# A change to a kernel

A Trainium2 kernel in Tile. Each change is traced through the code before it is run; then its result is given, and at the end why.

## The inputs

From the reference program:

~~~python
D_MODEL = 1024
BATCH = 1
SEQ = 512
DEPTH = 2
CTX_LEN = 256
GRID_W = 64
N_MOD = 6
RMS_EPS = 1e-6
NEG_INF = -1e30
D_POOL = D_MODEL // 2
POOL_WINDOWS = (2, 4, 8, 16)
D_POOL_GROUP = D_POOL // len(POOL_WINDOWS)
NA_HEAD_DIM = 64
D_NA = D_MODEL - D_POOL
NA_HEADS = D_NA // NA_HEAD_DIM
WIN_R = 8
WIN_C = 16
D_IN_EVEN = D_POOL + 3 * D_NA
RW_HEAD = 64
RW_HEADS = D_MODEL // RW_HEAD
DECAY_LORA = 64
AAA_LORA = 64
GATE_LORA = 128
GN_EPS = 64e-5
D_FF = 4 * D_MODEL
DEPTH_2 = 1
MLA_HEADS = 8
MLA_NOPE = 64
MLA_ROPE = 32
MLA_V = 64
MLA_Q_LORA = 512
MLA_KV_LORA = 256
DIL_HEADS = 8
DIL_HEAD_DIM = 64
DIL_PATTERNS = ((128, 1), (512, 4), (2048, 16))
DIL_WIDTH = DIL_HEADS * DIL_HEAD_DIM
MIX_WIDTH = MLA_HEADS * MLA_V + DIL_WIDTH
IN_COLS = MLA_Q_LORA + MLA_KV_LORA + MLA_ROPE + 3 * DIL_WIDTH
D_FF_2 = 2816
CONV_WIDTH = 3
ROPE_THETA = 10000.0
EPS = 1e-6
Q_BLOCK = 128
NEG_INF_2 = -1e30
_drawn_inputs = setup_inputs
def setup_inputs(seed=0):
    out = dict(first_inputs(seed))
    for name, value in second_inputs(seed + 1).items():
        if name != "x":
            out[name + "_2"] = value
    return out
def setup_inputs(seed=0):
    import zlib
    import numpy as np
    out = dict(_drawn_inputs(seed))
    spreads = {}
    factors = {'ev_rpb': 8.0,
     'rw_w1': 8.0,
     'rw_w2': 8.0,
     'rw_a0': 4.463,
     'rw_a1': 5.624,
     'rw_a2': 5.61,
     'rw_kk': 3.672,
     'rw_lnb': 8.0,
     'b_ada_2': 3.474,
     'g_mix_norm_2': 8.0,
     'g_q_lat_2': 8.0,
     'g_kv_lat_2': 8.0,
     'g_mla_q_nope_2': 8.0,
     'g_mla_q_pe_2': 8.0,
     'g_mla_k_nope_2': 8.0,
     'g_mla_k_pe_2': 8.0,
     'g_dil_q_2': 8.0,
     'g_dil_k_2': 8.0,
     'g_ffn_norm_2': 4.488,
     'b_conv_2': 8.0}
    for name, (base, spread) in spreads.items():
        noise = np.random.default_rng([zlib.crc32(name.encode()), seed]).standard_normal(out[name].shape)
        drawn = base * np.exp(spread * noise) if base else spread * noise
        out[name] = jnp.asarray(drawn.astype(out[name].dtype))
    for name, factor in factors.items():
        out[name] = (out[name] * factor).astype(out[name].dtype)
    return out
~~~

## The kernel

This version passes the check below. Parts that the changes do not touch are left out, as marked.

~~~python
import itertools
import math
from contextlib import ExitStack
import numpy as np
import concourse.bass as bass
import concourse.tile as tile
from concourse import mybir
F32 = mybir.dt.float32
F32R = mybir.dt.float32r
BF16 = mybir.dt.bfloat16
I32 = mybir.dt.int32
AF = mybir.ActivationFunctionType
ALU = mybir.AluOpType
AX = mybir.AxisListType
PSUM = bass.MemoryType.PSUM
DRAM = bass.MemoryType.DRAM
NX, NC_, D = 512, 256, 1024
NT = NX + NC_
NEG = -1e30
WSTART = (0, 8, 24, 32)
CH = 64
# ... lines 22 to 46 left out
NCOLS = _cols_layout()
CST = {}
def _consts():
    parts = {}
# ... lines 51 to 60 left out
        tt = np.arange(64)
# ... lines 62 to 71 left out
    strict = (s[:, None] < s[None, :]).astype(float)
    incl = (s[:, None] <= s[None, :]).astype(float)
    blk = np.concatenate([strict, incl], 1)
# ... lines 75 to 82 left out
    cols = []
# ... lines 84 to 103 left out
def prep(inp):
# ... lines 105 to 108 left out
    cols = np.zeros((128, NCOLS), np.float32)
    def put(name, arr):
        o, n = COLS[name]
        assert arr.shape == (128, n), (name, arr.shape)
        cols[:, o:o + n] = arr
# ... lines 114 to 132 left out
    one = np.ones(64, np.float32)
# ... lines 134 to 173 left out
    a["pos"] = np.ascontiguousarray(g["positions_2"].reshape(4, 128).T)
    return a
class Split:
    def __init__(self, pool, groups, tag="h", kb=8):
        self.t = {}
        for g, v, n, o in groups:
            self.t[g] = [pool.tile([128, kb, n], F32R, name=f"{tag}_{g}{p}", tag=f"{tag}_{g}{p}") for p in ("hi", "lo")]
    def tok(self, part, g):
# ... lines 182 to 187 stand in the diff
        nc = self.nc
        self.pools, self.side = [], {}
# ... lines 190 to 213 stand in the diff
        self.side[q] = side
        return q
    def const(self, name):
        o, n = CST[name]
        t = self.cp.tile([128, n], F32, name="c_" + name)
        self.nc.sync.dma_start(t, self.p.i["cst"][:, o:o + n])
# ... lines 220 to 452 stand in the diff
        self.stages = stages
        self.side = None
    def tap(self, name, ap):
        if self.dbg is not None and name in self.dbg:
            self.nc.sync.dma_start(self.dbg[name], ap)
    def col(self, name, j=0, n=1):
        o, k = COLS[name]
        return self.cols[:, o + j:o + j + n]
    def cst(self, name):
        o, n = CST[name]
        return self.cstt[:, o:o + n]
    def pt(self, tag, shape=(128, 512)):
        return self.psp[tag].tile(list(shape), F32, name=tag, tag=tag)
    def wload(self, src, n, queue=None):
# ... lines 467 to 469 left out
    def wsplit(self, src, n=2048, eng=None):
# ... lines 471 to 477 left out
    def mm3(self, out, lhs, rhs, first=True, last=True):
        mm = self.nc.tensor.matmul
        mm(out, lhs[0], rhs[0], start=first, stop=False)
        mm(out, lhs[0], rhs[1], start=False, stop=False)
        return mm(out, lhs[1], rhs[0], start=False, stop=last)
# ... lines 483 to 485 left out
    def rsqrt_small(self, v, n, g="", sqrt=True):
        nc = self.nc
        i = self.small.tile([128, n], I32, name="rs_r", tag=f"rs_r{g}")
        t = self.small.tile([128, n], F32, name="rs_t", tag=f"rs_t{g}")
        r = i.bitcast(F32)
        if sqrt:
            nc.scalar.activation(t, v, AF.Sqrt)
            nc.vector.reciprocal(r, t)
        else:
            nc.vector.tensor_scalar(i, v.bitcast(I32), -0.5, float(0x5F3759DF), ALU.mult, ALU.add)
        for _ in range(1 if sqrt else 3):
            nc.vector.scalar_tensor_tensor(t, r, -0.5, r, ALU.mult, ALU.mult)
            nc.vector.tensor_tensor(t, t, v, ALU.mult)
            nc.vector.scalar_tensor_tensor(r, t, 1.5, r, ALU.add, ALU.mult)
        return r
    def bcast(self, r, n, bc=None, ng=1, rb=None):
        nc = self.nc
        nt = n // 128
        rb = rb or self.tmp.tile([128, 4, 128], F32, name="rb", tag="t")
        nc.vector.tensor_copy(rb[:, :nt, :].rearrange("p t (g k) -> p t g k", g=ng),
                              r.rearrange("p (t g) -> p t g", g=ng).unsqueeze(3).to_broadcast([128, nt, ng, 128 // ng]))
        bc = self.pt("st") if bc is None else bc
        for tt in range(nt):
            nc.tensor.matmul(bc[:, tt * 128:(tt + 1) * 128], rb[:, tt, :], self.cst("ident"), start=True, stop=True)
        return bc
# ... lines 511 to 519 left out
        ps = self.pt(f"s{g}")
# ... lines 521 to 524 left out
                nc.tensor.matmul(ps[:, :256], self.cst("one").to_broadcast([128, 128]), sq, start=i == 0, stop=i == len(blocks) - 1)
# ... lines 526 to 539 left out
        for tt in range(2):
            nc.tensor.transpose(ps[:, 256 + tt * 128:384 + tt * 128], acc[:, tt * 128:(tt + 1) * 128], self.cst("ident"))
# ... lines 542 to 545 left out
        return self.bcast(r, 256, ps, rb=self.gt(g).rearrange("p (t k) -> p t k", t=2))
    def modulate(self, blocks, g, bc, acol, scol, hi, lo, f32=None):
# ... lines 548 to 559 left out
    def residual(self, xs, ys, g, bc, gcol, pool=False):
# ... lines 561 to 568 left out
        last = None
# ... lines 570 to 605 left out
        ps = self.pt(self.adatag)
        for v in range(nv):
            for m in range(2):
                nc.tensor.transpose(ps[:, (m * nv + v) * 128:(m * nv + v + 1) * 128], acc[v][:, m * 128:(m + 1) * 128], self.cst("ident"))
# ... lines 610 to 639 left out
        sums = {}
# ... lines 641 to 663 left out
            self.small = E(tc.tile_pool(name="small", bufs=3))
# ... lines 665 to 669 left out
            self.cols = c.tile([128, NCOLS], F32, name="cols")
            nc.sync.dma_start(self.cols, self.i["cols"])
            n = sum(CST["inve"])
            self.cstt = c.tile([128, n], F32, name="cst")
# ... lines 674 to 685 left out
        self.xp = self.tc.alloc_tile_pool(name=self.uniq("xp"), bufs=1, side="right")
# ... lines 687 to 693 left out
    def psum_swap(self, old, **bufs):
        for t in reversed(old):
            self.psp.pop(t).release()
        for t, b in bufs.items():
            self.psp[t] = self.tc.alloc_tile_pool(name="ps_" + t, bufs=b, space=PSUM)
# ... lines 699 to 709 left out
        _, v, n, o = g
# ... lines 711 to 792 left out
        def finish(g):
            gi, v = fine.index(g), g[1]
            if g[0] not in h:
                h[g[0]] = Split(act, [q for q in groups if q[0] == g[0]])
            hs = h[g[0]]
            self.modulate(self.stream(g), gi, bcs.pop(g), lambda i: A2[:, i, v:v + 1],
                          lambda i: self.mod[layer][:, 24 + i, v:v + 1], hs.tok(0, g), hs.tok(1, g))
# ... lines 800 to 868 left out
    def even_mixer(self, act, ap, kv, h):
        tc, nc = self.tc, self.nc
        vd = self.dram.tile([NX, 512], F32, name="v_rows")
# ... lines 872 to 895 left out
        self.side = self.ada_vec("ada0", "adab0", self.vecs01(), range(8, 20), self.mod[0])
        with ExitStack() as ctx:
            E = ctx.enter_context
            p1 = E(tc.tile_pool(name="ev1", bufs=2))
            p2 = E(tc.tile_pool(name="ev2", bufs=2))
# ... lines 901 to 964 left out
    def pool_group(self, p2, gi, ps, n, o, poolw, po):
        nc = self.nc
        W = n + 16
# ... lines 968 to 971 left out
        cur, s0, s1, h = up, 0, W, 0
# ... lines 973 to 984 left out
        ps = self.pt("st")
        nc.tensor.matmul(ps[:, :n], poolw[:, gi * 128:(gi + 1) * 128], t[:, :n], start=True, stop=True)
        nc.scalar.activation(po[:, gi, o:o + n], ps[:, :n], AF.Copy, scale=self.col("psc", gi))
    def attend(self, p2, qt, b, qP, kT, vd, vctx, chi, clo):
        nc = self.nc
        O = self.pt("st")
# ... lines 991 to 995 left out
        for hb in range(4):
# ... lines 997 to 1024 left out
            bi = self.pv(p2, O[:, hb * 128:(hb + 1) * 128], es, [[v[:, h * 64:(h + 1) * 64] for v in vs] for h in (hb * 2, hb * 2 + 1)])
# ... lines 1026 to 1030 left out
        if b is None:
            o = NX + qt * 128
            dst = lambda t: t[:, :, o:o + 128]
            src = O.rearrange("p (k t) -> p k t", k=4)
        else:
            dst = lambda t: t[:, :, :NX].rearrange("p k (r b c) -> p k r b c", r=8, b=4)[:, :, :, b, :]
            src = O.rearrange("p (k r c) -> p k r c", k=4, r=8)
        self.split_sb(dst(chi), dst(clo), src)
    def pv(self, pool, out, es, vs):
# ... lines 1040 to 1042 left out
        for e in es:
            pt = self.pt("b")
            for i in range(n):
                nc.tensor.transpose(pt[:, i * 128:(i + 1) * 128], e[:, i * 128:(i + 1) * 128], self.cst("ident"))
            pT = pool.tile([128, 512], F32, name="pT", tag="pT", bufs=3)
            nc.any.tensor_copy(pT[:, :n * 128], pt[:, :n * 128])
            pTs.append(pT)
        for i in range(n):
            for hh in range(2):
                bi = nc.tensor.matmul(out[hh * 64:(hh + 1) * 64], vs[hh][i], pTs[hh][:, i * 128:(i + 1) * 128], start=i == 0, stop=i == n - 1)
        return bi
    def layer1(self, bcs):
        tc, nc = self.tc, self.nc
        dt = lambda n, shape: self.dram.tile(shape, F32, name=n)
        self.kd, self.kkd = dt("kd", [8, 128, NT]), dt("kkd", [8, 128, NT])
        self.rd, self.vd = dt("rd", [8, 128, NX]), dt("vd", [D, NX])
        self.vt = dt("vt", [2, NT, D])
        self.zd, self.gd = dt("zd", [D, NX]), dt("gd", [D, NX])
        self.sd, self.td = dt("sd", [8, 2, 128, NT]), dt("td", [8, 2, 128, NT])
# ... lines 1062 to 1093 stand in the diff
        self.xp = tc.alloc_tile_pool(name="xp", bufs=1)
        self.x = self.xp.tile([128, 8, NX], F32, name="x")
        nc.sync.dma_start(self.x, xd)
        y = self.y = self.xp.tile([128, 8, NX], F32, name="y")
        gr = (("x", 0, NX, 0),)
        for g, _, n, o in self.halves(gr):
            for m in range(8):
                ps = self.pt("mm")
                for k in range(early, 8):
                    nc.tensor.matmul(ps[:, :n], wcol(m, k), z[:, k, o:o + n], start=k == early, stop=k == 7)
                nc.vector.tensor_tensor(y[:, m, o:o + n], ps[:, :n], yp[:, m, o:o + n], ALU.add)
        wop.release()
        scan.release("right")
        self.wpools(self.wctx)
        with ExitStack() as ctx:
            E = ctx.enter_context
# ... lines 1110 to 1118 left out
    def features(self, A1, bcs, xd):
# ... lines 1120 to 1122 left out
        mp, p2, hp, xxp = pool("l1m", 1), pool("l1f", 2), pool("l1h", 1), pool("l1x", 1)
# ... lines 1124 to 1134 left out
        parts = (("c", 0, NC_), ("x", 0, 255), ("x", 255, 257))
        for gi, (g, (_, o, n)) in enumerate(zip(self.halves(self.groups()), parts)):
# ... lines 1137 to 1149 left out
        self.tmp = pool("tmp", 3)
        self.psum(mm=4, st=3, a=1)
# ... lines 1152 to 1162 left out
        both, xo = self.groups(), (("x", 0, NX, 0),)
# ... lines 1164 to 1205 left out
        pss = [(self.pt("mm"), self.pt("mm")) for _ in both_lora]
        for part in parts:
# ... lines 1208 to 1210 left out
        for (_, _, func), ps in zip(both_lora, pss):
# ... lines 1212 to 1216 left out
        ps = self.pt("mm")
# ... lines 1218 to 1223 left out
        first = lambda j, wname, groups: (self.wsplit(self.i[wname][0]), mix(j, groups))
# ... lines 1225 to 1240 left out
        def evac_k(b, pss):
# ... lines 1242 to 1247 left out
                sq = self.tmp.tile([128, 512], F32, name="sq", tag="t")
# ... lines 1249 to 1255 left out
            for o, n in ((0, NC_), (NC_, NX)):
                bc = self.bcast(r[:, o // 64:(o + n) // 64], n, ng=2)
# ... lines 1258 to 1269 left out
        def values(first):
            w, act = first
            later = lambda: None
            for u in range(4):
                if u:
                    w = self.wsplit(self.i["wv"][u])
                cs = slice(u * 256, (u + 1) * 256)
                pairs = ((NX, 0), (0, NC_), (256, NC_ + 256))
                pss = [self.pt("mm") for _ in pairs]
# ... lines 1279 to 1285 left out
                for ps, (o, r0) in zip(pss, pairs):
# ... lines 1287 to 1290 left out
                    vt = p2.tile([128, NT], F32, name="vt", tag="kblk")[:, :512]
# ... lines 1292 to 1294 left out
                    if o < NX:
                        raw.append(p2.tile([128, NT], F32, name="vraw", tag="rev")[:, :512])
                        nc.scalar.copy(raw[-1], ps)
                later()
                def later(u=u, cs=cs, raw=raw, vts=vts):
                    for r0, vt in vts:
# ... lines 1301 to 1304 left out
                        for k in range(2):
                            r1 = (NC_ if r0 < NC_ else NT + NC_) - (r0 + k * 128 + 128)
                            nc.sync.dma_start(self.vt[1, r1:r1 + 128, cs], t[:, k * 256:(k + 1) * 256])
                    for m in range(2):
                        ps = self.pt("v")
                        for tt in range(4):
                            nc.tensor.transpose(ps[:, tt * 128:(tt + 1) * 128], raw[tt // 2][:, tt % 2 * 256 + m * 128:tt % 2 * 256 + (m + 1) * 128],
                                                self.cst("ident"))
                        t = p2.tile([128, NT], F32, name="vblk", tag="kkblk")[:, :NX]
                        nc.scalar.copy(t, ps)
                        nc.sync.dma_start(self.vd[u * 256 + m * 128:u * 256 + (m + 1) * 128, :], t)
            later()
        wv = first(3, "wv", both)
        for q in (self.tmp, lp, self.wrp, xxp, hp):
            q.release()
# ... lines 1320 to 1326 stand in the diff
        return scan
    def dense(self, ps, n, w, stride, off, act, o=0):
        hi, lo = act
        k1 = hi.shape[1]
        for k in range(k1):
            s = slice(k * stride + off, k * stride + off + 128)
            self.mm3(ps[:, :n], (w[0][:, s], w[1][:, s]), (hi[:, k, o:o + n], lo[:, k, o:o + n]), k == 0, k == k1 - 1)
    def rope_tables(self, p, t1):
# ... lines 1335 to 1339 left out
        nc.sync.dma_start(gn, self.i["grope"].to_broadcast([128, 192]))
# ... lines 1341 to 1348 left out
        rest = 2 * math.pi
# ... lines 1350 to 1361 left out
        for name, o, c0, half in (("qd", 0, 0, 32), ("kd", 64, 0, 32), ("q", 128, 32, 16), ("k", 160, 32, 16)):
# ... lines 1363 to 1374 left out
    def head_sums(self, t2, x, v):
        nc = self.nc
        _, h, c = x.shape
        sq = t2.tile([128, 512], F32, name="sq", tag="sq")[:, :h * c].rearrange("p (h c) -> p h c", h=h)
        nc.scalar.activation(sq, x, AF.Square)
        nc.vector.tensor_reduce(v, sq, AX.X, ALU.add)
    def rope(self, t2, x, tabs, dst):
        nc = self.nc
        sh = list(x.shape)
        half = sh[-1] // 2
# ... lines 1385 to 1393 left out
    def stage2(self, bcs):
# ... lines 1395 to 1397 left out
        with ExitStack() as ctx:
# ... lines 1399 to 1403 left out
            p1 = ctx1.enter_context(tc.tile_pool(name="s2a1", bufs=1))
            qlh, qll = p1.tile([128, 4, NX], F32R, name="qlh"), p1.tile([128, 4, NX], F32R, name="qll")
            kvh, kvl = p1.tile([128, 2, NX], F32R, name="kvh"), p1.tile([128, 2, NX], F32R, name="kvl")
            kt = p1.tile([128, 4, 32], F32, name="kt")
            sc = p1.tile([128, 1], F32, name="scg")
            nc.vector.tensor_scalar(sc, self.col("gq"), 96.0 ** -0.5, None, ALU.mult)
            t2 = ctx1.enter_context(tc.tile_pool(name="s2t", bufs=2))
# ... lines 1411 to 1449 left out
                        nc.tensor.transpose(ps[:, tt * 32:(tt + 1) * 32], kp[:, tt * 128:(tt + 1) * 128], self.cst("ident")[0:32, 0:32])
# ... lines 1451 to 1507 left out
                        nc.tensor.transpose(ps[0:96, tt * 128:(tt + 1) * 128], ys[tt][:, h], self.cst("ident"))
# ... lines 1509 to 1596 left out
        self.psum(mm=6, s0=1, s1=1)
# ... lines 1598 to 1646 left out
        qs = slice(i * 128, (i + 1) * 128)
# ... lines 1648 to 1675 left out
    ins = {k: nc.dram_tensor(f"in_{k}_dram", v.shape, mybir.dt.from_np(v.dtype), kind="ExternalInput").ap() for k, v in arrays.items()}
# ... lines 1677 to 1682 left out
~~~

## The check

Each version is built for the chip and then run in the instruction-level simulator with its race detector on. The run must end, and the outputs must be finite and agree with the reference within bounds. A version can fail by a data race, a semaphore race, a deadlock, NaN or inf, wrong values, a read of memory that it has not written, or a refusal by the build. The simulator fills memory that was never written with NaN and refuses most reads of bytes that still belong to an earlier tile. Tile gives a tile its slot at its first write; tiles of one tag take their slots in the order in which the code first writes them, while other ready work may be reordered; a deadlock over slots is found when the kernel is built.

## Change 1, to the kernel above

~~~diff
--- before.py
+++ after.py
@@ -182,6 +182,7 @@
         return self.t[g[0]][part][:, :, g[3] % NX:g[3] % NX + g[2]]
     def __call__(self, k, g):
         return [self.t[g[0]][p][:, k, g[3] % NX:g[3] % NX + g[2]] for p in (0, 1)]
+PINNED = ("EngineType.PE", "EngineType.DVE", "EngineType.Activation", "EngineType.Pool")
 class Scan:
     def __init__(self, prog):
         self.p, self.nc = prog, prog.nc
@@ -190,24 +191,28 @@
         self.cp = self.pool("sc_c", 1, "right")
         self.sp = self.pool("sc_s", 1, "right")
         self.hp = {0: self.pool("sc_h0", 1, "right")}
-        self.fp = self.pool("sc_f", 1, "right")
+        self.fp = {0: self.pool("sc_f", 1, "right")}
         self.mscan, self.bdiag = self.const("mscan"), self.const("bdiag")
         self.mreset = self.cp.tile([128, NT], BF16, name="mreset")
         nc.vector.memset(self.mreset, 1.0)
         nc.vector.memset(self.mreset[:, ::CH], 0.0)
-        self.P, self.Ld = {}, {}
+        self.P = []
+        for d in range(2):
+            P = self.cp.tile([128, NT // CH, 1 + CH], F32, name=f"P{d}")
+            nc.vector.memset(P[:, :, 0:1], 1.0)
+            self.P.append(P)
+        self.Ld = {}
         self.fixed(0)
         self.al = self.cp.tile([128, 8], F32, name="al")
         self.be = self.cp.tile([128, 8], F32, name="be")
         ka = prog.col("ka", 0, 8)
         nc.vector.tensor_scalar(self.al, ka, 0.5, None, ALU.mult)
         nc.vector.tensor_scalar(self.be, ka, -0.5, 1.0, ALU.mult, ALU.add)
+        self.B = {}
+        self.open = {"E": 0, "G": 0}
     def fixed(self, i):
-        nc = self.nc
-        P = self.P[i] = self.cp.tile([128, 2, NT // CH, 1 + CH], F32, name=f"P{i}")
-        nc.vector.memset(P[:, :, :, 0:1], 1.0)
         Ld = self.Ld[i] = self.cp.tile([128, 32, 32], F32, name=f"Ld{i}")
-        nc.gpsimd.memset(Ld[:, 24:, :], 0.0)
+        self.nc.gpsimd.memset(Ld[:, 24:, :], 0.0)
     def pool(self, name, bufs, side="left"):
         q = self.p.tc.alloc_tile_pool(name=name, bufs=bufs, side=side)
         self.pools.append(q)
@@ -220,233 +225,329 @@
         return t
     def late(self):
         nc = self.nc
-        self.p.psum_swap(("mm", "v"), u=2, z=1, y=1)
+        self.p.psum_swap(("mm", "v"), u=1, z=1, y=1, g=1)
         self.cp = self.pool("sc_c1", 1)
         self.tmp, self.zp = self.pool("tmp", 3), self.pool("sc_z", 3)
-        self.vp, self.xp = self.pool("sc_v", 2), self.pool("sc_x", 1)
+        self.vp, self.xp = self.pool("sc_v", 1), self.pool("sc_x", 1)
         self.hp[1] = self.pool("sc_h1", 1)
+        self.hp[2] = self.pool("sc_h2", 1)
+        self.fp[1] = self.pool("sc_f1", 1)
         self.fixed(1)
         self.T = self.cp.tile([128, 24, 64], F32, name="T")
         for q in (0, 2):
             nc.gpsimd.memset(self.T[q * 32:q * 32 + 32, :, 32:64], 0.0)
-    def interleave(self, work, steps, first=0):
-        for k, i in enumerate(work):
-            g = steps[first + k * (len(steps) - first) // len(work)]
-            self.p.tc.add_manual_dep(i, g.name, mybir.DependencyInfo(mybir.DependencyClass.NoSync, mybir.DependencyReason.DATA), reason="interleave")
+        cur = nc.cur_bb
+        self.mark = len(cur.bb.instructions)
+    def pin(self):
+        traced = self.nc.cur_bb.bb.instructions
+        last = {}
+        for i in traced[self.mark:]:
+            if str(i.engine) not in PINNED:
+                continue
+            if i.engine in last:
+                self.p.tc.add_manual_dep(i, last[i.engine], mybir.DependencyInfo(mybir.DependencyClass.NoSync, mybir.DependencyReason.DATA),
+                                         reason="order")
+            last[i.engine] = i.name
     def drop(self, q):
         q.release()
         self.pools.remove(q)
     def release(self, side):
         for q in [q for q in reversed(self.pools) if self.side[q] == side]:
             self.drop(q)
-    def front(self, blk):
+    order = staticmethod(lambda d, t: ((slice(0, NT), t),) if d == 0 else
+                         ((slice(0, NC_), t[:, NC_ - 1::-1]), (slice(NC_, NT), t[:, :NC_ - 1:-1])))
+    def elements(self, blk):
         nc = self.nc
         C0 = math.exp(-0.5)
         NP, NPC = NT // CH, NC_ // CH
+        dr1 = slice(64, 128)
+        v3 = lambda t: t.rearrange("p (c t) -> p c t", t=CH)
+        fp, P = self.fp[0], self.P
+        b = self.B[blk] = {}
+        def load(name, n, src, own=True):
+            q = self.fp[blk % 2] if own else fp
+            t = q.tile([128, n], F32, name=name, tag=name)
+            nc.sync.dma_start(t, src)
+            return t
+        def loads():
+            b["k"], b["kk"] = load("kin", NT, self.p.kd[blk]), load("kkin", NT, self.p.kkd[blk])
+            b["sg", 0], b["ta", 0] = load("sg", NT, self.p.sd[blk, 0], False), load("ta", NT, self.p.td[blk, 0], False)
+            b["r"] = load("rin", NX, self.p.rd[blk])
+            b["brk"] = fp.tile([128, 128], F32, name="brk", tag="brk")
+            nc.gpsimd.tensor_scalar(b["brk"], self.bdiag, self.p.col("rk", blk), None, ALU.mult)
+            b["bon"] = self.p.pt("a")
+            b["PC"] = self.hp[blk % 3].tile([128, 2, NP], F32, name="PC", tag="PC")
+        def decay(d):
+            def go():
+                if d:
+                    b["sg", 1], b["ta", 1] = load("sg", NT, self.p.sd[blk, 1], False), load("ta", NT, self.p.td[blk, 1], False)
+                s, ta = b["sg", d], b["ta", d]
+                cs = b["cs", d] = self.fp[min(blk, d)].tile([128, NT], F32, name="cs", tag="cs")
+                nc.vector.tensor_tensor_scan(cs, self.mreset, s, 0.0, ALU.mult, ALU.add)
+                nc.scalar.activation(P[d][:, :, 1:], v3(cs), AF.Exp, scale=-C0)
+                nc.scalar.activation(cs, cs, AF.Exp, scale=C0)
+                bk = b["bk", d] = fp.tile([128, NP, 3, CH], F32, name="bk", tag=f"bk{d}")
+                nc.scalar.activation(bk[:, :, 1, :], v3(ta), AF.Identity, scale=self.al[:, blk:blk + 1], bias=self.be[:, blk:blk + 1])
+                for o, t in self.order(d, b["kk"]):
+                    nc.vector.scalar_tensor_tensor(ta[:, o], ta[:, o], 1.0, t, ALU.add, ALU.mult)
+                nc.vector.tensor_copy(b["PC"][:, d], P[d][:, :, CH])
+            return go
+        def keys(d):
+            def go():
+                bk, cs = b["bk", d], b["cs", d]
+                f = bk[:, :, 1, :]
+                for o, t in self.order(d, b["k"]):
+                    c = slice(o.start // CH, o.stop // CH)
+                    nc.gpsimd.tensor_tensor(f[:, c], f[:, c], v3(t), ALU.mult)
+                nc.vector.tensor_tensor(bk[:, :, 0, :], v3(b["ta", d]), v3(cs), ALU.mult)
+                nc.scalar.copy(bk[dr1, :, 2, :], bk[dr1, :, 0, :])
+                pr = b["pr", d] = self.fp[min(blk, 1)].tile([128, NX], F32, name="prod", tag="prod" if blk else "sg")
+                r = b["r"]
+                nc.gpsimd.tensor_tensor(v3(pr), v3(r if d == 0 else r[:, ::-1]), f[:, NPC:], ALU.mult)
+            return go
+        def bonus(d):
+            def go():
+                bk, cs, pr = b["bk", d], b["cs", d], b["pr", d]
+                nc.vector.tensor_tensor(bk[:, :, 1, :], bk[:, :, 1, :], v3(cs), ALU.mult)
+                nc.tensor.matmul(b["bon"], b["brk"], pr if d == 0 else pr[:, ::-1], start=d == 0, stop=d == 1)
+                if d:
+                    vb = b["vb"] = (self.fp[1] if blk else self.hp[0]).tile([128, NX], F32, name="vb", tag="vb", bufs=3 if blk else 1)
+                    nc.scalar.copy(vb, b["bon"])
+            return go
+        return [loads] + [f(d) for d in range(2) for f in (decay, keys, bonus)]
+    def grams(self, blk):
+        nc = self.nc
+        NP, NPC = NT // CH, NC_ // CH
         ident = self.p.cst("ident")
-        fp, hp, P, Ld = self.fp, self.hp[blk % 2], self.P[blk % 2], self.Ld[blk % 2]
         dr = (slice(0, 64), slice(64, 128))
         v3 = lambda t: t.rearrange("p (c t) -> p c t", t=CH)
-        def load(name, n, src, bufs=None):
-            t = fp.tile([128, n], F32, name=name, tag=name, bufs=bufs)
-            nc.sync.dma_start(t, src)
-            return t
-        k, kk, r = load("kin", NT, self.p.kd[blk]), load("kkin", NT, self.p.kkd[blk]), load("rin", NX, self.p.rd[blk])
-        order = (lambda t: ((slice(0, NT), t),),
-                 lambda t: ((slice(0, NC_), t[:, NC_ - 1::-1]), (slice(NC_, NT), t[:, :NC_ - 1:-1])))
-        brk = hp.tile([128, 128], F32, name="brk")
-        nc.gpsimd.tensor_scalar(brk, self.bdiag, self.p.col("rk", blk), None, ALU.mult)
-        bon = self.p.pt("a")
-        TW, A = [], []
-        for d in range(2):
-            s, ta = load("sg", NT, self.p.sd[blk, d]), load("ta", NT, self.p.td[blk, d])
-            cs = fp.tile([128, NT], F32, name="cs", tag="cs")
-            nc.vector.tensor_tensor_scan(cs, self.mreset, s, 0.0, ALU.mult, ALU.add)
-            nc.scalar.activation(P[:, d, :, 1:], v3(cs), AF.Exp, scale=-C0)
-            nc.scalar.activation(cs, cs, AF.Exp, scale=C0)
-            bk = fp.tile([128, NP, 3, CH], F32, name="bk", tag="bk", bufs=2)
-            f = bk[:, :, 1, :]
-            nc.scalar.activation(f, v3(ta), AF.Identity, scale=self.al[:, blk:blk + 1], bias=self.be[:, blk:blk + 1])
-            for o, t in order[d](kk):
-                nc.vector.scalar_tensor_tensor(ta[:, o], ta[:, o], 1.0, t, ALU.add, ALU.mult)
-            for o, t in order[d](k):
-                c = slice(o.start // CH, o.stop // CH)
-                nc.vector.tensor_tensor(f[:, c], f[:, c], v3(t), ALU.mult)
-            pr = fp.tile([128, NX], F32, name="prod", tag="sg")
-            nc.vector.tensor_tensor(v3(pr), v3(r if d == 0 else r[:, ::-1]), f[:, NPC:], ALU.mult)
-            nc.tensor.matmul(bon, brk, pr if d == 0 else pr[:, ::-1], start=d == 0, stop=d == 1)
-            nc.vector.tensor_tensor(bk[:, :, 0, :], v3(ta), v3(cs), ALU.mult)
-            nc.vector.tensor_tensor(f, f, v3(cs), ALU.mult)
-            nc.scalar.copy(bk[dr[1], :, 2, :], bk[dr[1], :, 0, :])
-            ac, al = hp.tile([128, NPC, 1, CH], F32, name=f"ac{d}"), hp.tile([128, NP - NPC, 2, CH], F32, name=f"al{d}")
-            ks = (kk[:, :NC_], kk[:, NC_:]) if d == 0 else (kk[:, NC_ - 1::-1], kk[:, :NC_ - 1:-1])
-            for t, x, ps in ((ac, ks[0], slice(0, NPC)), (al, ks[1], slice(NPC, NP))):
-                nc.vector.scalar_tensor_tensor(t[:, :, 0, :], v3(x), -0.5, P[:, d, ps, :CH], ALU.mult, ALU.mult)
-            nc.vector.tensor_tensor(al[:, :, 1, :], v3(r if d == 0 else r[:, ::-1]), P[:, d, NPC:, 1:], ALU.mult)
-            tw = [hp.tile([128, 8 if i else 4, 2, 3 if i else 2, CH], F32, name=f"tw{d}{i}") for i in range(2)]
-            side = lambda h, c: bk[dr[h], c, h:h + 2, :].rearrange("p a t -> p (a t)")
-            for g in range(3):
-                na, t = (2, tw[1][:, g * 4 - 4:g * 4]) if g else (1, tw[0])
-                pss = [self.p.pt("a")[:, :4 * na * CH].rearrange("p (c a t) -> p c a t", c=4, a=na) for h in range(2)]
+        b, Ld = self.B[blk], self.Ld[blk % 2]
+        na = (1, 2, 2)
+        def piece(d, g):
+            def go():
+                hp = self.hp[blk % 3 if g == 2 else blk % 2]
+                kk, r, P = b["kk"], b["r"], self.P[d]
+                al = b["al", d, g] = hp.tile([128, 4, na[g], CH], F32, name="al", tag=f"al{d}{g}")
+                if d == 0:
+                    kt = kk[:, g * 256:g * 256 + 256]
+                    rt = r[:, g * 256 - 256:g * 256]
+                else:
+                    kt = kk[:, NC_ - 1::-1] if g == 0 else kk[:, ::-1][:, g * 256 - 256:g * 256]
+                    rt = r[:, ::-1][:, g * 256 - 256:g * 256]
+                ps = slice(g * 4, g * 4 + 4)
+                nc.vector.scalar_tensor_tensor(al[:, :, 0, :], v3(kt), -0.5, P[:, ps, :CH], ALU.mult, ALU.mult)
+                if g:
+                    nc.vector.tensor_tensor(al[:, :, 1, :], v3(rt), P[:, ps, 1:], ALU.mult)
+                tw = b["tw", d, g] = hp.tile([128, 4, 2, 1 + na[g], CH], F32, name="tw", tag=f"tw{d}{g}")
+                bk = b["bk", d]
+                side = lambda h, c: bk[dr[h], c, h:h + 2, :].rearrange("p a t -> p (a t)")
+                pss = [self.p.pt("a")[:, :4 * na[g] * CH].rearrange("p (c a t) -> p c a t", c=4, a=na[g]) for h in range(2)]
                 for c in range(4):
                     for h in range(2):
-                        rhs = al[dr[h], (g - 1) * 4 + c] if g else ac[dr[h], c]
-                        nc.tensor.matmul(pss[h][:, c], side(h, g * 4 + c), rhs.rearrange("p a t -> p (a t)"), start=True, stop=True)
+                        nc.tensor.matmul(pss[h][:, c], side(h, g * 4 + c), al[dr[h], c].rearrange("p a t -> p (a t)"), start=True, stop=True)
                 for h in range(2):
-                    mask = self.mscan.rearrange("p (a t) -> p a t", a=2)[:, :na].unsqueeze(1).to_broadcast([128, 4, na, CH])
-                    nc.vector.tensor_tensor(t[:, :, h, :na, :], pss[h], mask, ALU.mult)
-                if g == 1:
-                    continue
-                n, c0 = (8, 4) if g else (4, 0)
-                pts = [self.p.pt("a") for h in range(2)]
-                for c in range(n):
+                    mask = self.mscan.rearrange("p (a t) -> p a t", a=2)[:, :na[g]].unsqueeze(1).to_broadcast([128, 4, na[g], CH])
+                    nc.vector.tensor_tensor(tw[:, :, h, :na[g], :], pss[h], mask, ALU.mult)
+                pt = self.p.pt("a").rearrange("p (c h k) -> p c h k", c=4, h=2)
+                for c in range(4):
                     for h in range(2):
-                        nc.tensor.transpose(pts[h][:, c * 64:(c + 1) * 64], side(h, c0 + c), ident[dr[h], dr[h]])
-                for h in range(2):
-                    nc.scalar.copy(tw[g > 0][:, :, h, na, :], pts[h][:, :n * 64].rearrange("p (c k) -> p c k", k=64))
+                        nc.tensor.transpose(pt[:, c, h], side(h, g * 4 + c), ident[dr[h], dr[h]])
+                nc.scalar.copy(tw[:, :, :, na[g], :], pt)
                 for q in range(4):
                     rows = slice(q * 32, q * 32 + 32)
-                    nc.scalar.copy(Ld[rows, d * NP + c0:d * NP + c0 + n], tw[g > 0][rows, :, q // 2, 0, q % 2 * 32:q % 2 * 32 + 32])
-            TW.append(tw)
-            A.append((ac, al))
-        vb = hp.tile([128, NX], F32, name="vb")
-        nc.scalar.copy(vb, bon)
-        self.now = blk, TW, A, vb
-    def rest(self, z=None):
+                    nc.scalar.copy(Ld[rows, d * NP + g * 4:d * NP + g * 4 + 4], tw[rows, :, q // 2, 0, q % 2 * 32:q % 2 * 32 + 32])
+            return go
+        return [piece(d, g) for g in range(3) for d in range(2)]
+    def solve(self, blk):
+        nc, sp = self.nc, self.sp
+        Ld = self.Ld[blk % 2]
+        b = self.B[blk]
+        def steps(eng, r):
+            M, tmp = b["M"], b["Mt"]
+            for s in r:
+                a = M[:, s + 1:, s:s + 1].to_broadcast([128, 31 - s, s])
+                c = M[:, s:s + 1, :s].to_broadcast([128, 31 - s, s])
+                t = tmp[:, :(31 - s) * s].rearrange("p (a b) -> p a b", b=s)
+                eng.tensor_tensor(t, a, c, ALU.mult)
+                eng.tensor_tensor(M[:, s + 1:, :s], M[:, s + 1:, :s], t, ALU.add)
+        def start():
+            M = b["M"] = sp.tile([128, 32, 32], F32, name="M")
+            b["Mt"] = sp.tile([128, 32 * 32], F32, name="Mt", tag="Mt")
+            nc.vector.transpose(M, Ld.rearrange("p u t -> p t u"))
+        def last():
+            steps(nc.vector, range(21, 31))
+            nc.vector.memset(b["M"].rearrange("p a b -> p (a b)")[:, 0:1024:33], 1.0)
+        def back():
+            M = b["M"]
+            Dd = b["Dd"] = sp.tile([128, 32, 32], F32, name="Dd", tag="Mt")
+            nc.vector.transpose(Dd.rearrange("p u s -> p s u"), M.rearrange("p t s -> p s t"))
+            nc.vector.transpose(Ld.rearrange("p u t -> p t u"), M)
+        return [start, lambda: steps(nc.vector, range(1, 11)), lambda: steps(nc.gpsimd, range(11, 21)), last, back]
+    def fold(self, blk):
         nc = self.nc
         NP, NPC = NT // CH, NC_ // CH
-        blk, TW, A, vb = self.now
-        P, Ld = self.P[blk % 2], self.Ld[blk % 2]
-        rows = slice(blk * 128, (blk + 1) * 128)
         dr = (slice(0, 64), slice(64, 128))
-        T = self.T
-        tw = lambda d, p: TW[d][1][:, p - NPC] if p >= NPC else TW[d][0][:, p]
-        V = self.vp.tile([128, 2, NP, 64], F32, name="V")
-        for d in range(2):
-            for h in range(2):
-                cols = slice(blk * 128 + h * 64, blk * 128 + h * 64 + 64)
-                nc.sync.dma_start(V[dr[1 - h], d], self.p.vt[d, :, cols].rearrange("(c t) k -> t c k", t=CH))
-        sp = self.sp
-        M = sp.tile([128, 32, 32], F32, name="M")
-        tmp = sp.tile([128, 32 * 32], F32, name="Mt", tag="Mt")
-        nc.vector.transpose(M, Ld.rearrange("p u t -> p t u"))
-        for s in range(1, 31):
-            a = M[:, s + 1:, s:s + 1].to_broadcast([128, 31 - s, s])
-            b = M[:, s:s + 1, :s].to_broadcast([128, 31 - s, s])
-            t = tmp[:, :(31 - s) * s].rearrange("p (a b) -> p a b", b=s)
-            nc.gpsimd.tensor_tensor(t, a, b, ALU.mult)
-            nc.gpsimd.tensor_tensor(M[:, s + 1:, :s], M[:, s + 1:, :s], t, ALU.add)
-        nc.gpsimd.memset(M.rearrange("p a b -> p (a b)")[:, 0:1024:33], 1.0)
-        Tt = Ld
-        Dd = sp.tile([128, 32, 32], F32, name="Dd", tag="Mt")
-        nc.vector.transpose(Tt.rearrange("p u t -> p t u"), M)
-        nc.vector.transpose(Dd.rearrange("p u s -> p s u"), M.rearrange("p t s -> p s t"))
-        for q in range(4):
-            r = slice(q * 32, q * 32 + 32)
-            c0 = (q % 2) * 32
-            nc.scalar.copy(T[r, :, c0:c0 + 32], Dd[r, :24, :])
-        F = sp.tile([128, 24, 32], F32, name="F")
-        for d in range(2):
-            us = slice(d * NP, (d + 1) * NP)
-            fps = self.p.pt("f")
-            for p in range(NP):
+        T, Tt = self.T, self.Ld[blk % 2]
+        b = self.B[blk]
+        tw = lambda d, p: b["tw", d, p // 4][:, p % 4]
+        bank = {}
+        def diag(qs):
+            def go():
+                for q in qs:
+                    r = slice(q * 32, q * 32 + 32)
+                    c0 = (q % 2) * 32
+                    nc.scalar.copy(T[r, :, c0:c0 + 32], b["Dd"][r, :24, :])
+            return go
+        def low(d, i):
+            def go():
+                us = slice(d * NP, (d + 1) * NP)
+                if (d, i) == (0, 0):
+                    b["F"] = self.sp.tile([128, 24, 32], F32, name="F")
+                ps, F = self.p.pt("fg"[d]), b["F"]
+                for p in range(NP):
+                    for h in range(2):
+                        u, a, c = d * NP + p, h * 64, h * 64 + 32
+                        lhs, rhs = (tw(d, p)[a:a + 32, h, 0, 32:64], b["Dd"][a:a + 32, u, :]) if i == 0 else (Tt[c:c + 32, u, :], F[c:c + 32, u, :])
+                        nc.tensor.matmul(ps[c:c + 32, p * 32:(p + 1) * 32], lhs, rhs, start=True, stop=True)
                 for h in range(2):
-                    a, b = h * 64, h * 64 + 32
-                    nc.tensor.matmul(fps[b:b + 32, p * 32:(p + 1) * 32], tw(d, p)[a:a + 32, h, 0, 32:64], Dd[a:a + 32, d * NP + p, :],
-                                     start=True, stop=True)
-            for h in range(2):
-                b = h * 64 + 32
-                nc.scalar.copy(F[b:b + 32, us], fps[b:b + 32, :NP * 32].rearrange("p (c k) -> p c k", k=32))
-            tps = self.p.pt("f")
-            for p in range(NP):
-                for h in range(2):
-                    b = h * 64 + 32
-                    nc.tensor.matmul(tps[b:b + 32, p * 32:(p + 1) * 32], Tt[b:b + 32, d * NP + p, :], F[b:b + 32, d * NP + p, :], start=True, stop=True)
-            for h in range(2):
-                b = h * 64 + 32
-                nc.scalar.copy(T[b:b + 32, us, 0:32], tps[b:b + 32, :NP * 32].rearrange("p (c k) -> p c k", k=32))
-        FX = [self.xp.tile([128, 4, 2, 2 if g else 1, CH], F32, name=f"FX{g}") for g in range(3)]
-        for g in range(3):
-            n = 2 if g else 1
-            for c0 in range(0, 4, 4 // n):
-                pp = self.p.pt("f").rearrange("p (c d k) -> p c d k", c=4 // n, d=2)
+                    c = h * 64 + 32
+                    nc.scalar.copy(F[c:c + 32, us] if i == 0 else T[c:c + 32, us, 0:32], ps[c:c + 32, :NP * 32].rearrange("p (c k) -> p c k", k=32))
+            return go
+        def into(g, c0):
+            def go():
+                n = 2 if g else 1
+                if c0 == 0:
+                    b["FX", g] = self.xp.tile([128, 4, 2, n, CH], F32, name="FX", tag=f"FX{g}")
+                FX = b["FX", g]
+                pp = self.p.pt("fg"[c0 // 2]).rearrange("p (c d k) -> p c d k", c=4 // n, d=2)
                 for c in range(4 // n):
                     for d in range(2):
                         for h in range(2):
                             nc.tensor.matmul(pp[dr[h], c, d], T[dr[h], d * NP + g * 4 + c0 + c, :],
                                              tw(d, g * 4 + c0 + c)[dr[h], h, 1:].rearrange("p a k -> p (a k)"), start=True, stop=True)
-                nc.scalar.copy(FX[g][:, c0:c0 + 4 // n].rearrange("p c d a k -> p c d (a k)"), pp)
-        Y = self.p.pt("y")
+                nc.scalar.copy(FX[:, c0:c0 + 4 // n].rearrange("p c d a k -> p c d (a k)"), pp)
+            return go
+        return [diag((0, 1)), diag((2, 3)), low(0, 0), low(1, 0), low(0, 1), low(1, 1),
+                into(0, 0), into(1, 0), into(1, 2), into(2, 0), into(2, 2)]
+    def values(self, blk, g):
+        V = self.B[blk]["V", g] = self.vp.tile([128, 2, 4, 64], F32, name="V", tag=f"V{g}")
+        for d in range(2):
+            for h in range(2):
+                cols = slice(blk * 128 + h * 64, blk * 128 + h * 64 + 64)
+                self.nc.sync.dma_start(V[slice(64 - h * 64, 128 - h * 64), d], self.p.vt[d, g * 256:g * 256 + 256, cols].rearrange("(c t) k -> t c k", t=CH))
+    def chain(self, blk):
+        nc = self.nc
+        NP, NPC = NT // CH, NC_ // CH
+        dr = (slice(0, 64), slice(64, 128))
+        b = self.B[blk]
+        PC = b["PC"]
+        tw = lambda d, p: b["tw", d, p // 4][:, p % 4]
         each = [(h, d) for h in range(2) for d in range(2)]
-        yc = lambda p, d: slice((p - 4) * 64, (p - 3) * 64) if d == 0 else slice((NP - 1 - p) * 64, (NP - p) * 64)
-        val = lambda h, d, p: V[dr[1 - h], d, p]
-        for p in range(NPC, NP):
-            for h, d in each:
-                nc.tensor.matmul(Y[dr[h], yc(p, d)], val(h, d, p), tw(d, p)[dr[1 - h], h, 1, ::1 - 2 * d], start=p == NPC and d == 0, stop=False)
+        yc = lambda p, d: slice((p - NPC) * 64, (p - NPC + 1) * 64) if d == 0 else slice((NP - 1 - p) * 64, (NP - p) * 64)
+        val = lambda h, d, p: b["V", p // 4][dr[1 - h], d, p % 4]
+        Y = b["Y"] = self.p.pt("y")
         def begin(p):
             U = self.p.pt("u")
             for h, d in each:
-                bi = nc.tensor.matmul(U[dr[h], d * 64:d * 64 + 64], tw(d, p)[dr[1 - h], h, 0], val(h, d, p), start=d == 0, stop=p == 0 and d == 1)
-            return U, bi
+                nc.tensor.matmul(U[dr[h], d * 64:d * 64 + 64], tw(d, p)[dr[1 - h], h, 0], val(h, d, p), start=d == 0, stop=p == 0 and d == 1)
+            return U
         def zbegin(p):
             zq = self.p.pt("z")[:, :128].rearrange("p (d k) -> p d k", d=2)
             for h, d in each:
                 nc.tensor.matmul(zq[dr[h], d], tw(d, p)[dr[1 - h], h, 2 if p >= NPC else 1], val(h, d, p), start=d == 0, stop=False)
             return zq
-        steps = self.steps = []
-        Z, zq, (U, bi) = None, zbegin(0), begin(0)
+        Z, zq, U = None, zbegin(0), begin(0)
         for p in range(NP):
             g, c = p // 4, p % 4
-            at = [A[d][1][:, p - NPC] if g else A[d][0][:, p] for d in range(2)]
+            at = [b["al", d, g][:, c] for d in range(2)]
             if 0 < p < NP - 1:
                 zq = zbegin(p)
             if Z is not None:
                 for h, d in each:
-                    bi = nc.tensor.matmul(U[dr[h], d * 64:d * 64 + 64], at[d][dr[h], 0], Z[dr[h], d], start=False, stop=d == 1)
-            steps.append(bi.ins)
+                    nc.tensor.matmul(U[dr[h], d * 64:d * 64 + 64], at[d][dr[h], 0], Z[dr[h], d], start=False, stop=d == 1)
             X = self.zp.tile([128, 2, 64], F32, name="X")
             nc.scalar.copy(X, U[:, :128].rearrange("p (d k) -> p d k", d=2))
+            if Z is not None and p + 1 < NP:
+                nc.tensor.matmul(zq, self.p.cst("ident"), Z, start=False, stop=False)
+            yield
             Zn = None
             if p + 1 < NP:
-                if Z is not None:
-                    nc.tensor.matmul(zq, self.p.cst("ident"), Z, start=False, stop=False)
-                U, bn = begin(p + 1)
+                FX = b["FX", g]
                 for h, d in each:
-                    bi = nc.tensor.matmul(zq[dr[h], d], FX[g][dr[h], c, d, 1 if g else 0], X[dr[h], d], start=False, stop=d == 1)
-                steps.append(bi.ins)
+                    nc.tensor.matmul(zq[dr[h], d], FX[dr[h], c, d, 1 if g else 0], X[dr[h], d], start=False, stop=d == 1)
                 Zn = self.zp.tile([128, 2, 64], F32, name="Z")
-                nc.vector.tensor_tensor(Zn, zq, P[:, :, p, CH:].to_broadcast([128, 2, 64]), ALU.mult)
-            if g:
+                nc.vector.tensor_tensor(Zn, zq, PC[:, :, p].unsqueeze(2).to_broadcast([128, 2, 64]), ALU.mult)
+                U = begin(p + 1)
+            if p < NPC:
+                for q in range(NPC + 2 * p, NPC + 2 * p + 2):
+                    for h, d in each:
+                        nc.tensor.matmul(Y[dr[h], yc(q, d)], val(h, d, q), tw(d, q)[dr[1 - h], h, 1, ::1 - 2 * d], start=q == NPC and d == 0, stop=False)
+            else:
+                FX = b["FX", g]
                 for h, d in each:
                     tk = slice(None, None, 1 - 2 * d)
                     nc.tensor.matmul(Y[dr[h], yc(p, d)], Z[dr[h], d], at[d][dr[h], 1, tk], start=False, stop=False)
-                    nc.tensor.matmul(Y[dr[h], yc(p, d)], X[dr[h], d], FX[g][dr[h], c, d, 0, tk], start=False, stop=p == NP - 1 and d == 1)
+                    nc.tensor.matmul(Y[dr[h], yc(p, d)], X[dr[h], d], FX[dr[h], c, d, 0, tk], start=False, stop=p == NP - 1 and d == 1)
             Z = Zn
-        y = self.tmp.tile([128, NX], F32, name="ysb", tag="t")
-        nc.scalar.copy(y, Y)
+            yield
+    def finish(self, blk):
+        b = self.B[blk]
+        y = b["y"] = self.tmp.tile([128, NX], F32, name="ysb", tag="ysb", bufs=1)
+        self.nc.scalar.copy(y, b["Y"])
         if blk == 0:
             self.p.tap("ysum0", y)
-        sq = self.tmp.tile([128, 512], F32, name="sq", tag="t")
-        nc.scalar.activation(sq, y, AF.Square)
-        Y = self.p.pt("f")
-        for tt in range(4):
-            nc.tensor.matmul(Y[:, tt * 2:tt * 2 + 2], sq[:, tt * 128:(tt + 1) * 128], self.p.cst("sel64"), start=True, stop=True)
-        v = self.p.small.tile([128, 8], F32, name="gnv", tag="gnv")
-        nc.vector.tensor_scalar(v, Y[:, :8], 64e-5, None, ALU.add)
-        r = self.p.rsqrt_small(v, 8, sqrt=False)
-        g = self.tmp.tile([128, NX], F32, name="rb", tag="t")
-        bc = self.p.bcast(r, NX, Y, ng=2, rb=g.rearrange("p (t k) -> p t k", k=128))
-        vd = sq
-        nc.sync.dma_start(vd, self.p.vd[rows, :])
-        nc.gpsimd.tensor_tensor(vd, vd, vb, ALU.mult)
-        nc.sync.dma_start(g, self.p.gd[rows, :])
-        nc.vector.scalar_tensor_tensor(y, y, self.p.col("lng", blk), bc, ALU.mult, ALU.mult)
-        nc.vector.scalar_tensor_tensor(y, y, self.p.col("lnb", blk), vd, ALU.add, ALU.add)
-        if z is not None:
-            nc.vector.tensor_tensor(z, y, g, ALU.mult)
-            return
-        nc.vector.tensor_tensor(y, y, g, ALU.mult)
-        nc.sync.dma_start(self.p.zd[rows, :], y)
+    def readout(self, blk, z=None):
+        nc = self.nc
+        b = self.B[blk]
+        rows = slice(blk * 128, (blk + 1) * 128)
+        def stats():
+            y = b["y"]
+            sq = b["sq"] = self.tmp.tile([128, 512], F32, name="sq", tag="sq", bufs=1)
+            nc.scalar.activation(sq, y, AF.Square)
+            ps = b["ps"] = self.p.pt("f")
+            for tt in range(4):
+                nc.tensor.matmul(ps[:, tt * 2:tt * 2 + 2], sq[:, tt * 128:(tt + 1) * 128], self.p.cst("sel64"), start=True, stop=True)
+            v = b["v"] = self.p.small.tile([128, 8], F32, name="gnv", tag="gnv")
+            nc.vector.tensor_scalar(v, ps[:, :8], 64e-5, None, ALU.add)
+            nc.sync.dma_start(sq, self.p.vd[rows, :])
+            nc.gpsimd.tensor_tensor(sq, sq, b["vb"], ALU.mult)
+        def spread():
+            r = self.p.rsqrt_small(b["v"], 8, sqrt=False)
+            g = b["g"] = self.tmp.tile([128, NX], F32, name="rb", tag="g", bufs=1)
+            b["bc"] = self.p.bcast(r, NX, b["ps"], ng=2, rb=g.rearrange("p (t k) -> p t k", k=128))
+            nc.sync.dma_start(g, self.p.gd[rows, :])
+        def apply():
+            y = b["y"]
+            nc.vector.scalar_tensor_tensor(y, y, self.p.col("lng", blk), b["bc"], ALU.mult, ALU.mult)
+            nc.vector.scalar_tensor_tensor(y, y, self.p.col("lnb", blk), b["sq"], ALU.add, ALU.add)
+            nc.vector.tensor_tensor(y if z is None else z, y, b["g"], ALU.mult)
+            if z is None:
+                nc.sync.dma_start(self.p.zd[rows, :], y)
+        return [stats, spread, apply]
+    def slot(self, blk, work=()):
+        at = {}
+        def put(pieces, places):
+            for f, k in zip(pieces, places, strict=True):
+                at.setdefault(k, []).append(f)
+        put(self.fold(blk)[9:], (0, 1))
+        if blk + 1 < 8:
+            put(self.solve(blk + 1), (0, 1, 2, 9, 10))
+            put(self.fold(blk + 1)[:9], (11, 12, 13, 14, 15, 16, 19, 20, 23))
+            put([lambda: self.values(blk + 1, 0), lambda: self.values(blk + 1, 1)], (8, 16))
+        if blk:
+            put([lambda: self.values(blk, 2)], (0,))
+        if blk > 0:
+            put(self.readout(blk - 1), (3, 5, 6))
+        if blk + 2 < 8:
+            put(self.elements(blk + 2), (0, 2, 4, 8, 7, 10, 12))
+            put(self.grams(blk + 2), (13, 14, 17, 18, 21, 22))
+        for k, f in work:
+            at.setdefault(k, []).append(f)
+        for k, _ in enumerate(self.chain(blk)):
+            for f in at.pop(k, ()):
+                f()
+        assert not at
+        self.finish(blk)
 class Prog:
     def __init__(self, tc, ins, out, dbg=None, stages=(0, 1, 2)):
         self.tc, self.nc, self.i, self.out, self.dbg = tc, tc.nc, ins, out, dbg
@@ -1062,32 +1163,40 @@
         xd = dt("xd", [128, 8, NX])
         scan = self.features(self.make_cols(1, self.col("ng", 32, 8), 1, 0, True), bcs, xd)
         scan.late()
-        scan.rest()
-        for blk in range(1, 7):
-            scan.front(blk)
-            scan.rest()
-        scan.front(7)
-        scan.drop(scan.fp)
+        fold = scan.fold(0)
+        for g in range(3):
+            scan.values(0, g)
+        for f in scan.elements(1) + fold[:9] + scan.grams(1):
+            f()
+        for blk in range(7):
+            scan.slot(blk)
+        scan.drop(scan.fp[0])
         scan.drop(scan.hp[0])
         wop = tc.alloc_tile_pool(name="l1w", bufs=1, side="right")
         z, yp = wop.tile([128, 8, NX], F32, name="z"), wop.tile([128, 8, NX], F32, name="yp")
         w = [wop.tile([128, 2048], F32, name=f"wo{u}") for u in range(4)]
         for u in range(4):
             nc.sync.dma_start(w[u], self.i["wo"][u])
-        scan.rest(z[:, 7, :])
         early = 6
-        for k in range(7):
+        for k in range(early):
             nc.sync.dma_start(z[:, k, :], self.zd[k * 128:(k + 1) * 128, :])
         wcol = lambda m, k: w[m // 2][:, k * 256 + m % 2 * 128:k * 256 + m % 2 * 128 + 128]
-        work = []
-        for m in range(8):
-            for n in range(2):
-                ps, o = self.pt("a"), slice(n * 256, n * 256 + 256)
-                for k in range(early):
-                    bi = nc.tensor.matmul(ps[:, :256], wcol(m, k), z[:, k, o], start=k == 0, stop=k == early - 1)
-                    work.append(bi.ins)
-                nc.scalar.copy(yp[:, m, o], ps[:, :256])
-        scan.interleave(work, scan.steps)
+        def part(i, half):
+            def go():
+                m, o = i // 2, slice(i % 2 * 256, i % 2 * 256 + 256)
+                ps = parts[i] if half else self.pt("a")
+                parts[i] = ps
+                for k in range(half * 3, half * 3 + 3):
+                    nc.tensor.matmul(ps[:, :256], wcol(m, k), z[:, k, o], start=k == 0, stop=k == early - 1)
+                if half:
+                    nc.scalar.copy(yp[:, m, o], ps[:, :256])
+            return go
+        parts = {}
+        scan.slot(7, [(2 + (2 * i + half) * 22 // 32, part(i, half)) for i in range(16) for half in range(2)])
+        nc.sync.dma_start(z[:, 6, :], self.zd[6 * 128:7 * 128, :])
+        for f in scan.readout(7, z[:, 7, :]):
+            f()
+        scan.pin()
         scan.release("left")
         self.psum(mm=4, s0=1, s1=1, s2=1, b=1)
         self.adatag = "b"
@@ -1320,7 +1429,8 @@
         self.wrp = pool("wrp", 1)
         self.psum(a=3, f=1, mm=3, v=1)
         scan = Scan(self)
-        scan.front(0)
+        for f in scan.elements(0) + scan.grams(0) + scan.solve(0):
+            f()
         values(wv)
         for q in (self.wrp, p2, mp, self.wsp):
             q.release()
~~~

### Trace

1. Hunks in order.
- `PINNED` is a list of four engine names.
- `__init__`: `fp` becomes a dict, and `P` becomes two shared tiles `[128,12,65]`. `fixed` keeps only `Ld`.
- `late`: PSUM `u=1, z=1, y=1, g=1`. `sc_v` drops to 1 buf. New left SBUF pools are `sc_h2` and `sc_f1`.
- `pin` replaces `interleave` and adds NoSync edges in trace order per engine.
- `front` splits into `elements` (tags `kin kkin rin sg ta cs bk0 bk1 prod vb brk PC`) and `grams` (tags `al{d}{g}`, `tw{d}{g}`, with one `a` tile for the transposes).
- `rest` splits into `solve`, `fold` (banks `f`, `g`), `values` (`V0..V2`), `chain`, `finish` and `readout` (`ysb sq g`).
- `slot` places pieces at chain steps 0 to 23.
- `layer1`: new driver, `wo` partial sums in slot 7, `z[:, 6]` loaded later.
- `features` calls `elements(0) + grams(0) + solve(0)`.

2. PSUM banks after `late`: a 3 + f 1 + u 1 + z 1 + y 1 + g 1 = 8, the full count per partition, so they fit.

3. Slot cycles under `pin`. Does any first write wait for a release traced later? Step 2p follows the first half of trip p, and step 2p+1 follows the second.
- `a` (3): `bon` is live from step 8 to the copy at 12. `grams` starts at 13 and needs 2 + 1. In slot 7 each `parts[i]` is copied out before `i+1` opens.
- `decay(1)` at 7 precedes `bonus(0)` at 8. Its `cs` goes to `fp[min(blk, d)]` = `fp[1]`, while `cs` of d=0 sits in `fp[0]`. `ta` d=0 was last read at 4.
- `prod` (1): written 4, read 8, rewritten 10.
- `vb` (3): at slot 3 step 12, blocks 3, 4 and 5 are live. Block 2 was read at step 3.
- `tw`/`al` g=0 of blk+2 at 13 and 14: block blk read them through step 6.
- `V0` at 8, last read 6. `V1` at 16, last read 14. `FX0` at 19 and `FX1` at 20, last read 15.
- `f`: `into(2,0)` at 0, `readout` 3 to 6, `low` from 13.
- `u` (1): `begin(p + 1)` follows the `X` copy.

Every release is traced before the write that needs it, so no cycle appears.

4. Data lifetimes. `P[d]` is rewritten at steps 2 and 7 of slot blk, after `grams(blk+1)` read it in the previous slot. The chain reads the copy `PC`, written in `decay`. `T` is last read at step 1 and rewritten at 11. `hp[0]` and `fp[0]` are dropped after slot 6. Block 7 uses `hp[1]` (7%2 = 7%3 = 1), and `vb` of block 6 is in `fp[1]`. `z[:, :6]` needs `zd` of block 5, stored in slot 6. `zd[6]` is stored at slot 7 step 6, before its load is traced. These reads all have writers.

5. SBUF space. Between `late()` and `scan.drop(scan.fp[0])` all Scan pools are open together. Bytes per partition after the change, left side:
- `sc_c1`: `Ld` 4096 + `T` 6144 = 10240
- `tmp`: 3 × 2048 = 6144
- `sc_z`: 2 tags × 3 × 512 = 3072
- `sc_v`: 3 × 2048 = 6144
- `sc_x`: 2048 + 4096 + 4096 = 10240
- `sc_h1`: blocks 1, 4 and 7 put g=2 here too. `al` 2 × (1024+2048+2048) = 10240, `tw` 2 × (4096+6144+6144) = 32768, `PC` 96, giving 43104
- `sc_h2`: 2 × (2048+6144) + 96 = 16480
- `sc_f1`: `kin`, `kkin`, `cs` 3 × 3072 + `rin` 2048 + `prod` 2048 + `vb` 3 × 2048 = 19456

Left total 114880.

Right side:
- `sc_c`: 512 + 512 + 1536 + 2 × 3120 + 4096 + 64 = 12960
- `sc_s`: 4096 + 4096 + 3072 = 11264
- `sc_h0`: 43104 + `vb` 2048 = 45152
- `sc_f`: 5 × 3072 + 2048 + 512 + 2 × 9216 = 36352

Right total 105728.

The sum is 220608 B = 215.4 KiB, before `cols`, `cstt`, `small` and `mod`, whose sizes are in lines left out.

6. The limit. The Trainium skill, "SBUF — State Buffer", gives 224 KiB active per partition less a 16 KiB descriptor scratch, about 208 KiB = 212992 B usable. The same sum for the passing version checks that figure:
- Left: 16480 + 6144 + 3072 + 12288 + 10240 + 45568 = 93792.
- Right: 12960 + 11264 + 45568 + 35840 = 105632.
- Total: 199424 B, which leaves 13568 B for the persistent tiles and is consistent with a pass.

The change adds 21184 B. `sc_h2` and `sc_f1` add 35936, against savings of 6240 (`P`), 6144 (`V`) and about 2400 elsewhere. The Scan pools alone exceed 212992 by 7616 B, and the unseen tiles only add to that. The left and right stacks cannot both be placed.

7. Transposes in `grams`. `pt = self.p.pt("a")` is one bank. `nc.tensor.transpose(pt[:, c, h], side(h, ...), ident[dr[h], dr[h]])` alternates operands at partitions 0 and 64, and each writes all 128 output partitions. The removed `pts = [self.p.pt("a") for h in range(2)]` gave each row tile its own bank. The Trainium skill, "PSUM — Partial Sum Buffer", states that different row tiles must not access one bank at the same time and that software has to order them. Nothing stands between h=0 and h=1, so this is a bank conflict at the first `grams(0)` piece if the kernel ever runs.

8. `U` in `chain`. `begin(p + 1)` writes `U[dr[h]]` from rows `dr[1 - h]` and now comes after the `FX` matmuls. The next write to `U[dr[h]]` uses rows `dr[h]` and waits on `Z`, which depends on the `FX` matmuls only, not on `begin`. Earlier, `begin` preceded those matmuls, so the `Z` wait covered it. This is a second possible row-tile conflict, met later than step 7.

9. Smaller places. `rt = r[:, g * 256 - 256:g * 256]` at g=0 is the slice `-256:0`, empty and unused under `if g:`. How the builder treats it is not printed. The new GpSimd operands (`f`, `k`, `r`, `pr`) are all SBUF. The DVE steps in `solve` take both inputs from partition 0. The start flag on `Y` still falls on the first matmul per half (`q == NPC and d == 0`).

10. Weighing. The space overrun of steps 5 and 6 holds on every schedule and is met at build, before any instruction runs. The row-tile conflict of step 7 comes second, since it needs a run, and step 8 comes third. If the usable SBUF were the full 224 KiB and the unseen tiles fit in under 9 KiB, step 7 would be the first failure. The forecast is a refusal by the build for lack of SBUF space.

Verdict before the run: the build refuses it (chance of passing: 6 in 100).

### Result

The version failed with a data race.

~~~text
PsumBankConflict: PSUM bank conflict (core 0): PE WRITE(a_12832) and the earlier PE WRITE(a_12832) both use PSUM bank 2, partitions 0-31, and nothing orders them: the earlier instruction is PE instruction #6528 and engine PE is only synchronized with PE instructions through #6522. PSUM collision: two Tensor Engine matmuls from different row tiles (stationary operands at SBUF partitions 0 and 64, tiling mode 64x128) write the same PSUM bank quadrant (partitions 0-127 and 0-127) without ordering. The PE array runs different row tiles of one tiling mode concurrently; on trn2 this is NRT error 1004 (PSUM_COLLISION) at 4 or more fp32 columns per matmul and silently wrong sums at 1-2 columns.
Prior Instruction I-12833 :  PE Matmult wait:S[DVE_49]>=1369 out=[dt.float32@a_12832_set:[[512, 128], [1, 64]]] in=[dt.float32@cst_80_set:[[197, 64], [1, 64]], dt.float32@bk_12783_set:[[2304, 64], [1, 128]]] start_tensor_calc=True stop_tensor_calc=True is_transpose=True tile_size=(64, 128) tile_position=(0, 0) 
Current Instruction I-12834 :  PE Matmult out=[dt.float32@a_12832_set+64:[[512, 128], [1, 64]]] in=[dt.float32@cst_80_set+12672:[[197, 64], [1, 64]], dt.float32@bk_12783_set+147520:[[2304, 64], [1, 128]]] start_tensor_calc=True stop_tensor_calc=True is_transpose=True tile_size=(64, 128) tile_position=(64, 0) 
~~~

## Trying a fix

Step 7 found it: prior I-12833 reads partition 0, current I-12834 partition 64; both write `a_12832`, bank 2, with PE synchronized only through #6522. The transposes need a bank per row tile. Step 8's slip with `begin(p + 1)` needs an ordering wait and is mended too.

~~~diff
--- before.py
+++ after.py
@@ -349,9 +349,10 @@
                     mask = self.mscan.rearrange("p (a t) -> p a t", a=2)[:, :na[g]].unsqueeze(1).to_broadcast([128, 4, na[g], CH])
                     nc.vector.tensor_tensor(tw[:, :, h, :na[g], :], pss[h], mask, ALU.mult)
-                pt = self.p.pt("a").rearrange("p (c h k) -> p c h k", c=4, h=2)
+                pts = [self.p.pt("a")[:, :4 * CH].rearrange("p (c k) -> p c k", c=4) for h in range(2)]
                 for c in range(4):
                     for h in range(2):
-                        nc.tensor.transpose(pt[:, c, h], side(h, g * 4 + c), ident[dr[h], dr[h]])
-                nc.scalar.copy(tw[:, :, :, na[g], :], pt)
+                        nc.tensor.transpose(pts[h][:, c], side(h, g * 4 + c), ident[dr[h], dr[h]])
+                for h in range(2):
+                    nc.scalar.copy(tw[:, :, h, na[g], :], pts[h])
                 for q in range(4):
                     rows = slice(q * 32, q * 32 + 32)
@@ -473,4 +474,5 @@
             Zn = None
             if p + 1 < NP:
+                U = begin(p + 1)
                 FX = b["FX", g]
                 for h, d in each:
@@ -478,5 +480,4 @@
                 Zn = self.zp.tile([128, 2, 64], F32, name="Z")
                 nc.vector.tensor_tensor(Zn, zq, PC[:, :, p].unsqueeze(2).to_broadcast([128, 2, 64]), ALU.mult)
-                U = begin(p + 1)
             if p < NPC:
                 for q in range(NPC + 2 * p, NPC + 2 * p + 2):
~~~

Each transpose bank now has one row tile. A piece opens four `a` tiles over three slots, but the fourth waits only for the first mask product, traced earlier. With `begin(p + 1)` before the `FX` matmuls, the wait on `Z` covers it; the single `u` slot is freed by the earlier `X` copy. No SBUF is added, and the build already placed the pools. A fault in the later slots, or in lines left out, remains possible; a pass is likely. Chance of passing: 82 in 100.

The patched version passed the check.

The pass confirms that one `a` bank per row tile clears the message, with the slots and SBUF still sufficient; it says nothing of a chip, where the patched version was not run. The patch cures the fault. It gives up the single merged transpose tile and copy, and the place of `begin(p + 1)` after the `Zn` product. The move in `chain` was not tested alone, so its need is not proven.

## Why change 1 failed

The deciding rule is in the Trainium skill, "PSUM — Partial Sum Buffer": different row tiles of one tiling mode must not write one bank and quadrant at once, even on disjoint columns, and software must order them. Before the change, `pts = [self.p.pt("a") for h in range(2)]` protected these transposes. A chip would be harmed: that page gives error 1004 at 4 or more fp32 columns, and these write 64.

The trace in hindsight. Step 10 ranked step 7 second because step 6 was false: "The left and right stacks cannot both be placed." The build placed them. The sentence of step 10 that the overrun "holds on every schedule and is met at build" is false with it. On a recount the sums hold (114880 + 105728 = 220608 B), which lies between 212992 B and 224 KiB = 229376 B, 8768 B under the latter.

Step 6 assumed that the builder reserves the 16 KiB descriptor scratch. Its check proved nothing, since 199424 B fits under either limit. The 208 KiB figure of "SBUF — State Buffer" and this build disagree, and no printed line says why. The refusal rested on unknown builder behaviour, while step 7 rested on printed lines and deserved first rank.

The possible `U` conflict of step 8 was never reported: the failing run stopped in `grams`, before `chain`, and the patched version moved `begin(p + 1)` in the same try. By the printed order step 8 holds, but no run shows it.

To carry over. When a change merges PSUM tiles or moves matmuls, check whether any two TensorE writes from different row tiles of one tiling mode land in the same bank and quadrant with no wait that orders them. An SBUF total between 208 and 224 KiB is an open question, and it should not outrank a fault that the printed lines make certain.
